# A change to a kernel

A Trainium2 kernel in Tile. Each change is traced through the code before it is run; then its result is given, and at the end why.

## The inputs

From the reference program:

~~~python
D_MODEL = 1024
BATCH = 1
SEQ = 1024
DEPTH = 2
DEC_BATCH = 1
DEC_SEQ = 32
PAST_LEN = 256
CHUNK = 64
N_MIXERS = 2
N_SGU_LAYERS = (DEPTH + 1) // 2
N_POOL_LAYERS = DEPTH // 2
D_SGU = 2 * D_MODEL
SGU_GROUPS = 8
SGU_GROUP_DIM = D_SGU // SGU_GROUPS
SGU_LEN = 128
POOL_WINDOWS = (2, 4, 8, 16)
POOL_GROUPS = len(POOL_WINDOWS)
POOL_GROUP_DIM = D_MODEL // POOL_GROUPS
POOL_MAX_W = max(POOL_WINDOWS)
POOL_STATE = POOL_MAX_W - 1
D_FF = 4 * D_MODEL
N_MOD = 6
EPS = 1e-6
kernel_name = "hybrid_sgu_pool_stream_encoder_step"
_drawn_inputs = setup_inputs
def setup_inputs(seed: int = 0) -> dict:
    key = jax.random.key(seed)
    ks = jax.random.split(key, 20)
    f32 = jnp.float32
    nrm = lambda k, shape, s=1.0: (jax.random.normal(k, shape, f32) * s)
    return {
        "x_prompt": nrm(ks[0], (BATCH, SEQ, D_MODEL)),
        "x_sample": nrm(ks[1], (DEC_BATCH, DEC_SEQ, D_MODEL)),
        "cache_pool": nrm(ks[2], (N_POOL_LAYERS, DEC_BATCH, POOL_STATE, D_MODEL)),
        "c_prompt": nrm(ks[3], (BATCH, D_MODEL)),
        "c_sample": nrm(ks[4], (DEC_BATCH, D_MODEL)),
        "g_norm": 1.0 + nrm(ks[5], (DEPTH, 4, D_MODEL), 0.05),
        "w_ada": nrm(ks[6], (DEPTH, D_MODEL, N_MOD * D_MODEL), 0.5 * D_MODEL ** -0.5),
        "b_ada": nrm(ks[7], (DEPTH, N_MOD * D_MODEL), 0.02),
        "sgu_w_in": nrm(ks[8], (N_SGU_LAYERS, D_MODEL, 2 * D_SGU), D_MODEL ** -0.5),
        "sgu_g_v": 1.0 + nrm(ks[9], (N_SGU_LAYERS, D_SGU), 0.05),
        "sgu_w_s": nrm(ks[10], (N_SGU_LAYERS, SGU_GROUPS, SGU_LEN, SGU_LEN), SGU_LEN ** -0.5),
        "sgu_b_s": 1.0 + nrm(ks[11], (N_SGU_LAYERS, SGU_GROUPS, SGU_LEN), 0.1),
        "sgu_w_out": nrm(ks[12], (N_SGU_LAYERS, D_SGU, D_MODEL), D_SGU ** -0.5),
        "pool_w_grp": nrm(ks[13], (N_POOL_LAYERS, POOL_GROUPS, POOL_GROUP_DIM, POOL_GROUP_DIM), POOL_GROUP_DIM ** -0.5),
        "pool_scale": 1.0 + nrm(ks[14], (N_POOL_LAYERS, D_MODEL), 0.1),
        "ffn_w_up": nrm(ks[15], (DEPTH, D_MODEL, D_FF), D_MODEL ** -0.5),
        "ffn_w_down": nrm(ks[16], (DEPTH, D_FF, D_MODEL), D_FF ** -0.5),
    }
def setup_inputs(seed=0):
    import zlib
    import numpy as np
    out = dict(_drawn_inputs(seed))
    spreads = {}
    factors = {}
    for name, (base, spread) in spreads.items():
        noise = np.random.default_rng([zlib.crc32(name.encode()), seed]).standard_normal(out[name].shape)
        drawn = base * np.exp(spread * noise) if base else spread * noise
        out[name] = __import__('jax').numpy.asarray(drawn.astype(out[name].dtype))
    for name, factor in factors.items():
        out[name] = (out[name] * factor).astype(out[name].dtype)
    return out
~~~

## The kernel

This version passes the check below. Parts that the changes do not touch are left out, as marked.

~~~python
from collections import deque
from contextlib import ExitStack
import concourse.bass as bass
import concourse.tile as tile
from concourse import mybir
from concourse.masks import make_identity
from concourse._compat import with_exitstack
F32 = mybir.dt.float32
F32R = mybir.dt.float32r
AF = mybir.ActivationFunctionType
ALU = mybir.AluOpType
AX = mybir.AxisListType
P = 128
D = 1024
KB = D // P
SEQ = 1024
DEC = 32
SGU = 2048
FF = 4096
EPS = 1e-6
HALO = 16
NV = 2
TILES = [(0, 384, 0), (384, 384, 0), (768, 256, DEC)]
NT = len(TILES)
W_SLOTS = 16
RAW_SLOTS = 3
WINDOWS = (2, 4, 8, 16)
@with_exitstack
def tile_stream_encoder_step(
# ... lines 30 to 38 left out
    b_ada,
    sgu_w_in,
    sgu_g_v,
    sgu_w_s,
    sgu_b_s,
    sgu_w_out,
    pool_w_grp,
    pool_scale,
# ... lines 47 to 51 left out
    state_sgu_sample,
    state_pool_sample,
):
    nc = tc.nc
    act = nc.scalar.activation
    mm = nc.tensor.matmul
    time = {"pe": 0.0, "dve": 0.0}
    def tick(us):
        time["pe"] += us
        time["dve"] = max(time["dve"], time["pe"] - 3.0)
    def on_dve(op, fixed, rate):
        def run(out, *args, **kw):
            n = 1
            for k in out.shape[1:]:
                n *= k
            time["dve"] += fixed + n / rate
            return op(out, *args, **kw)
        return run
    tt = on_dve(nc.vector.tensor_tensor, 0.16, 930.0)
    stt = on_dve(nc.vector.scalar_tensor_tensor, 0.16, 840.0)
    ts = on_dve(nc.vector.tensor_scalar, 0.1, 930.0)
    def pool(name, **kw):
        return ctx.enter_context(tc.tile_pool(name=name, bufs=1, reuse_waits="tile", **kw))
    const = pool("const")
    work = pool("work")
    psum = pool("psum", space=bass.MemoryType.PSUM)
    dram = pool("dram", space=bass.MemoryType.DRAM)
    ncol = [p + s for _, p, s in TILES]
    segs = [
        [(0, p, 0)] + ([(p, s, 1)] if s else []) for _, p, s in TILES
    ]
    hh = [None] * NT
    hl = [None] * NT
    hs = const.tile([P, KB, 2 * DEC], F32R, name="hs")
    acc = [const.tile([P, KB, HALO + n], F32, name=f"acc{t}") for t, n in enumerate(ncol)]
    xd = [dram.tile([P, KB, n], F32, name=f"xd{t}") for t, n in enumerate(ncol)]
    vd = dram.tile([SEQ + DEC, SGU], F32, name="vd")
    LAST = [(0, 0, P), (P, 0, P), (ncol[-1] - P, P - DEC, DEC)]
    xtd = dram.tile([P, len(LAST), D], F32, name="xtd")
    ident = const.tile([P, P], F32, name="ident")
    make_identity(nc, ident)
    onesr = const.tile([P, P], F32R, name="ones")
    one = work.tile([P, 384], F32, tag="c", bufs=3, name="one")
    nc.vector.memset(one[:, :P], 1.0)
    nc.vector.tensor_copy(onesr, one[:, :P])
    ones = onesr.bitcast(F32)
    pick = const.tile([P, 64], F32, name="pick")
    nc.vector.memset(pick, 0.0)
    nc.vector.memset(pick[:, 31:32], 1.0)
    inv = const.tile([P, 16], F32, name="inv")
    epsT = const.tile([P, 1], F32, name="eps")
    nc.vector.memset(epsT, EPS * D / P)
    eps1 = const.tile([P, 1], F32, name="eps1")
    nc.vector.memset(eps1, EPS)
    for i in range(16):
        nc.vector.memset(inv[:, i : i + 1], 1.0 / (i + 1))
    def A(t, kb, c0=0, w=None):
        w = ncol[t] - c0 if w is None else w
        return acc[t][:, kb, HALO + c0 : HALO + c0 + w]
    def room(part, t, name, dtype=F32):
        return work.tile([P, KB, ncol[t]], dtype, tag=f"h{part}{t}", bufs=1, name=name)
    def ps_up(name):
        return psum.tile([P, 512], F32, tag="pu", bufs=2, name=name)
    def ps_dn(name):
        return psum.tile([P, 512], F32, tag="pd", bufs=3, name=name)
    def ps_ms(name):
        return psum.tile([P, 512], F32, tag="pm", bufs=3, name=name)
    def t_m(name):
        return work.tile([P, 384], F32, tag="m", bufs=3, name=name)
    def t_c(name):
        return work.tile([P, 384], F32, tag="c", bufs=3, name=name)
    def t_st(name):
        return work.tile([P, 4], F32, tag="st", bufs=6, name=name)
    def t_x(name, shape):
        return work.tile(shape, F32, tag="x3", bufs=3, name=name)
    def t_raw(name):
        return work.tile([P, 1024], F32, tag="raw", bufs=RAW_SLOTS, name=name)
# ... lines 129 to 139 left out
    for i, parts in enumerate(rows):
        n = sum(k for _, k in parts)
        raw = t_m(f"row{i}")
# ... lines 143 to 152 left out
        v = const.tile([P, n], F32, name=f"vec{i}")
        nc.vector.tensor_copy(v, pt[:, :n])
        vecs.append(v)
        if i == 2:
            csil = const.tile([P, KB, NV], F32, name="csil")
            nc.vector.tensor_copy(csil, pt[:, 64:80].rearrange("p (v k) -> p k v", v=NV))
            csil32 = work.tile([P, NV, 256], F32, tag="aa", bufs=1, name="csil32").rearrange(
# ... lines 160 to 167 left out
    def g_of(l, f):
        return gT[:, (l * 4 + f) * 8 : (l * 4 + f) * 8 + 8]
    ssx = const.tile([P, 9], F32, name="ssx")
    nc.vector.memset(ssx, 1.0)
    mod = const.tile([P, 2, 48, NV], F32, name="mod")
    coef = const.tile([P, 2, 4, NV, 8], F32, name="coef")
    stream = []
    witem = {}
    def add_w(key, ap, shape):
        stream.append(("w", key, ap, shape))
    def add_ada(l, j):
        sl, q = j // 2, j % 2
        stream.append(
            (
                "ada",
                (l, sl, q),
                w_ada[l][q * 512 : (q + 1) * 512, sl * 256 : (sl + 1) * 256].rearrange(
                    "(k p) f -> p k f", p=P
                ),
                (4, 256),
            )
        )
    def add_x(b):
        if b < 8:
            ap = x_prompt[0, b * P : (b + 1) * P, :]
        else:
            ap = x_sample[0]
        stream.append(("x", b, ap, None))
    def v_item(p, q):
        return (
            ("v", p, q),
            sgu_w_in[0][q * 256 : (q + 1) * 256, SGU + p * 512 : SGU + (p + 1) * 512].rearrange(
                "(k p) f -> p k f", p=P
            ),
            (2, 512),
        )
    def w_vpiece(p):
        for q in range(4):
            add_w(*v_item(p, q))
    def w_group(g):
        for k in range(2):
            f = 2 * g + k
            add_w(
                ("u", g, k),
                sgu_w_in[0][:, f * P : (f + 1) * P].rearrange("(k p) f -> p k f", p=P),
                (8, P),
            )
        for q in range(2):
            add_w(
                ("o", g, q),
                sgu_w_out[0][g * 256 : (g + 1) * 256, q * 512 : (q + 1) * 512].rearrange(
                    "(k p) d -> p k d", p=P
                ),
                (2, 512),
            )
    def w_chunk(n):
        l, c, _ = passes[n]
        for j in range(4):
            f = 4 * c + j
            add_w(
                ("up", n, j),
                ffn_w_up[l][:, f * P : (f + 1) * P].rearrange("(k p) f -> p k f", p=P),
                (8, P),
            )
        for q in range(4):
            add_w(
                ("dn", n, q),
                ffn_w_down[l][c * 512 : (c + 1) * 512, q * 256 : (q + 1) * 256].rearrange(
                    "(j p) d -> p j d", p=P
                ),
                (4, 256),
            )
    every = list(range(NT))
    passes = [(0, c, every) for c in range(6)]
    passes += [(0, c, [t]) for t in every for c in (6, 7)]
    passes += [(1, c, [t]) for t in every for c in (0, 1)]
    passes += [(1, c, every) for c in range(2, 8)]
    rest = []
    def some_ada(n):
        for _ in range(min(n, len(rest))):
            add_ada(*rest.pop(0))
    for b in range(3):
        add_x(b)
    for q in range(4):
        if q == 3:
            for b in range(3, 6):
# ... lines 254 to 256 left out
        for p in range(2):
            add_w(*v_item(p, q))
    first_ada = len(stream)
    for b in range(6, 9):
        add_x(b)
    rest += [(0, j) for j in range(16, 48)]
    some_ada(10)
    for p in range(2, 4):
        w_vpiece(p)
        some_ada(8)
    for g in range(8):
        w_group(g)
        if g > 0:
            some_ada(2)
    some_ada(99)
    rest += [(1, j) for j in (*range(8, 16), *range(8), *range(16, 48))]
    for n in range(len(passes)):
        w_chunk(n)
        if n > 0:
            some_ada(10)
    some_ada(99)
    worder = [s[1] for s in stream if s[0] == "w"]
    wpos = {k: i for i, k in enumerate(worder)}
    wdone = set()
    raws = {}
    loads = {}
    state = {"issued": 0, "next": 0, "raw": 0}
    deferred = []
    def in_raw(k):
        return not (stream[k][0] == "ada" and k < first_ada)
    def issue():
        while state["issued"] < len(stream):
            k = state["issued"]
            kind, key, ap, shape = stream[k]
            if in_raw(k):
                if state["raw"] == RAW_SLOTS:
                    return
                state["raw"] += 1
                r = t_raw(f"raw{k}")
            else:
                r = work.tile([P, 1024], F32, tag="W", bufs=W_SLOTS, name=f"raw{k}")
            if kind == "x":
                nr = P if key < 8 else DEC
                i = nc.sync.dma_start(r[:nr, :], ap)
            else:
                i = nc.sync.dma_start(r.rearrange("p (a b) -> p a b", a=shape[0]), ap)
            raws[k] = r
            loads[key] = i.ins
            state["issued"] += 1
    def do_w(key, r):
        wh = work.tile([P, 1024], F32R, tag="W", bufs=W_SLOTS, name="wh_" + "_".join(map(str, key)))
        wl = work.tile([P, 1024], F32R, tag="W", bufs=W_SLOTS, name="wl_" + "_".join(map(str, key)))
        act(out=wh, in_=r, func=AF.Copy)
        tt(out=wl, in0=r, in1=wh.bitcast(F32), op=ALU.subtract)
        witem[key] = (wh, wl)
# ... lines 312 to 318 left out
        slot = {1: (0, 0), 2: (1, 1), 4: (2, 2), 5: (3, 3)}.get(which)
# ... lines 320 to 348 left out
        def fold():
            pb = ps_ms(f"adat{l}_{sl}")
            for h in range(2):
                nc.tensor.transpose(pb[:, h * P : (h + 1) * P], s[:, h * P : (h + 1) * P], ident)
            red = t_st(f"adar{l}_{sl}")
            nc.vector.tensor_reduce(
                out=red.rearrange("p (h m) -> p h m", h=2),
                in_=pb[:, :256].rearrange("p (h c m) -> p h m c", h=2, c=4)[:, :, 0:NV, :],
                op=ALU.add,
                axis=AX.X,
            )
            ada_finish(l, sl, red.rearrange("p (s h m) -> p s h m", s=1, h=2))
        deferred.append(fold)
    def do_ada(l, sl, q, r):
        if q == 0:
            ada_acc[0] = work.tile([P, NV, 256], F32, tag="aa", bufs=1, name=f"aa{l}_{sl}")
        aa = ada_acc[0]
# ... lines 366 to 395 left out
            def fold2():
                pb = ps_ms(f"adat{l}_{sl}")
                nc.tensor.transpose(pb[:, :P], s[:, :P], ident)
                ada_finish(
                    l,
                    sl - 3,
                    pb[:, :P].rearrange("p (v h m) -> p m h v", v=NV, h=2)[:, 0:4],
                )
            deferred.append(fold2)
        deferred.append(fold)
    def run_deferred():
        for _ in range(len(deferred)):
            deferred.pop(0)()
# ... lines 409 to 419 left out
        for half in range(2):
# ... lines 421 to 430 left out
    def stream_ready():
        k = state["next"]
        if k >= len(stream):
            return False
        if stream[k][0] == "w":
            i = wpos[stream[k][1]] - W_SLOTS // 2
            return i < 0 or worder[i] in wdone
        return True
    def stream_step():
        k = state["next"]
        kind, key, ap, shape = stream[k]
        issue()
        run_deferred()
        r = raws.pop(k)
        if kind == "w":
            do_w(key, r)
        elif kind == "ada":
            (do_ada_pe if k < first_ada else do_ada)(*key, r)
        else:
            do_x(key, r)
        state["next"] += 1
        if in_raw(k):
            state["raw"] -= 1
        issue()
    def need_w(key):
        while key not in witem:
            assert stream_ready(), key
            stream_step()
        return witem[key]
    def need_ada(l, which):
        k = max(i for i, s in enumerate(stream) if s[0] == "ada" and s[1] == (l, which * 4 + 3, 1))
        while state["next"] <= k:
            assert stream_ready()
            stream_step()
        run_deferred()
        run_deferred()
    def w_finish(key):
        wdone.add(key)
    fillers = deque()
    sticky = []
    turn = [0]
    gates = {}
    def pull(force=False):
        def open_(f):
            return force or gates.get(f[0], 0.0) <= time["pe"]
        if sticky:
            f = sticky[-1]
            if not open_(f):
                return False
            sticky.pop()
        else:
            ready = [f for f in list(fillers)[:2] if open_(f)]
            if not ready:
                return False
            turn[0] += 1
            f = ready[-1 if turn[0] % 3 == 2 else 0]
        try:
            step = next(f[1])
        except StopIteration:
            fillers.remove(f)
            return True
        if step is True:
            sticky.append(f)
        elif step is not False:
            gates[f[0]] = max(time["pe"], time["dve"]) + step
        return True
    def weave(streams=1):
        if streams:
            n = 0
            run_deferred()
            while n < streams and stream_ready():
                stream_step()
                n += 1
        while time["dve"] < time["pe"] and fillers:
            if not pull():
                break
    def finish(tag):
        while any(f[0] == tag for f in fillers):
            pull(True)
    def spread(t, ss, tag, out, dg):
        npr, nsm = TILES[t][1], TILES[t][2]
        blk = [(c * P, P) for c in range(npr // P)] + ([(npr, nsm)] if nsm else [])
        nb = len(blk)
        ms, r0, q = t_st(f"ms_{tag}"), t_st(f"r0_{tag}"), t_st(f"q_{tag}")
        ts(ms[:, :nb], ss[:, :nb], 1.0 / D, EPS, op0=ALU.mult, op1=ALU.add)
        act(out=r0[:, :nb], in_=ms[:, :nb], func=AF.Sqrt)
        nc.vector.reciprocal(out=r0[:, :nb], in_=r0[:, :nb])
        tt(out=q[:, :nb], in0=r0[:, :nb], in1=r0[:, :nb], op=ALU.mult)
        stt(out=q[:, :nb], in0=q[:, :nb], scalar=-0.5, in1=ms[:, :nb], op0=ALU.mult, op1=ALU.mult)
# ... lines 520 to 528 left out
    class Stat:
        def __init__(self, t, tag, split=True):
            self.t, self.tag, self.n, self.split = t, tag, ncol[t], split
        def square(self, k, src=None):
            if k == 0:
                self.sq = room("l", self.t, f"sq_{self.tag}")
            sq = self.sq
            w = 1 if src is None else 2
            act(
                out=sq[:, k, :] if w == 1 else sq[:, k : k + 2, :],
                in_=A(self.t, k) if w == 1 else src,
                func=AF.Square,
            )
            if w == 1:
                for j in [k - 1] if k < 7 else [6, 7]:
                    if j > 0:
                        tt(out=sq[:, 0, :], in0=sq[:, 0, :], in1=sq[:, j, :], op=ALU.add)
            else:
                for j in [k - 2] if k < 6 else [4, 6]:
                    if j > 0:
                        tt(out=sq[:, 0:2, :], in0=sq[:, 0:2, :], in1=sq[:, j : j + 2, :], op=ALU.add)
                if k == 6:
                    tt(out=sq[:, 0, :], in0=sq[:, 0, :], in1=sq[:, 1, :], op=ALU.add)
            if k + w == KB and self.split:
                self.parts = [
                    work.tile([P, 384], F32R, tag=g, bufs=3, name=f"s{g}_{self.tag}") for g in "cm"
                ]
                a, b = (x[:, : self.n] for x in self.parts)
                act(out=a, in_=sq[:, 0, :], func=AF.Identity, bias=epsT)
                stt(
                    out=b,
                    in0=sq[:, 0, :],
                    scalar=epsT,
                    in1=a.bitcast(F32),
                    op0=ALU.add,
                    op1=ALU.subtract,
                )
        def finish(self, out):
            n = self.n
            yield 1.2
            pn = ps_ms(f"pn_{self.tag}")
            for i, x in enumerate(self.parts):
                mm(pn[:, :n], onesr, x[:, :n], start=i == 0, stop=i == 1)
            tick(0.4)
            q = t_m(f"q_{self.tag}")[:, :n]
            r = work.tile([P, 384], F32, tag="rr", bufs=2, name=f"r_{self.tag}")[:, :n]
            act(out=r, in_=pn[:, :n], func=AF.Abs_reciprocal_sqrt, scale=1.0 / D)
            act(out=q, in_=r, func=AF.Square)
            yield 2.5
            stt(out=q, in0=pn[:, :n], scalar=-0.5 / D, in1=q, op0=ALU.mult, op1=ALU.mult)
            stt(out=r, in0=q, scalar=1.5, in1=r, op0=ALU.add, op1=ALU.mult)
            out.append(r)
            yield False
# ... lines 582 to 585 left out
        def load(k2):
            xos[k2] = t_x(f"xo_{tag}_{k2}", [P, 2, n])
            nc.sync.dma_start(xos[k2], xd[t][:, 2 * k2 : 2 * k2 + 2, :])
# ... lines 589 to 592 left out
        for half in range(2):
# ... lines 594 to 616 left out
    def modulate(st, l, cf, sh, keep=False):
        t = st.t
        got = []
        yield from st.finish(got)
        yield from apply(t, l, cf, sh, got[0])
    def apply(t, l, cf, sh, r, keep=False):
        hh[t] = room("h", t, f"hh{l}_{cf}_{t}", F32R)
        hl[t] = room("l", t, f"hl{l}_{cf}_{t}", F32R)
        for k in range(KB):
            for c0, w, v in segs[t]:
# ... lines 627 to 638 left out
                stt(
                    out=hl[t][:, k, c0 : c0 + w],
                    in0=a,
                    scalar=b,
                    in1=hh[t][:, k, c0 : c0 + w].bitcast(F32),
                    op0=ALU.add,
                    op1=ALU.subtract,
                )
            yield False
    def first_norm(t):
        n = ncol[t]
        nb = 3
        cp = t_c(f"r_h0_{t}")
        got = []
        yield from spread(t, ssx[:, 3 * t : 3 * t + nb], f"h0_{t}", got, cp)
        act(out=cp[:, :n], in_=got[0][:, :n], func=AF.Copy)
        yield "statistics"
        yield from apply(t, 0, 0, 0, cp, keep=True)
    def products(ps, n, terms):
        last = len(terms) - 1
        tick(3 * len(terms) * (0.004 + n / 2265.0))
        for i, (wh, wl, rh, rl) in enumerate(terms):
            mm(ps[:, :n], wh, rh, start=i == 0, stop=False)
            mm(ps[:, :n], wh, rl, start=False, stop=False)
            mm(ps[:, :n], wl, rh, start=False, stop=i == last)
    ssqv = const.tile([P, 9, 4], F32, name="ssqv")
    nc.vector.memset(ssqv, 1.0)
    def v_mm(ps, p, b, ks):
        if b < 8:
            t, c0, m = min(b // 3, 2), (b - 3 * min(b // 3, 2)) * P, P
        else:
            t, c0, m = 2, 256, DEC
        for k in ks:
            wh, wl = need_w(("v", p, k // 2))
            o = (k % 2) * 512
            if b == 8:
                a = hs[:, k, :]
                tick(0.46)
                mm(ps[: 2 * m, :], a, wh[:, o : o + 512], start=k == 0, stop=False)
                mm(ps[: 2 * m, :], a, wl[:, o : o + 512], start=False, stop=k == KB - 1)
                if k % 2 == 1:
                    w_finish(("v", p, k // 2))
                continue
            tick(0.69)
            a_h = hh[t][:, k, c0 : c0 + m]
            a_l = hl[t][:, k, c0 : c0 + m]
            mm(ps[:m, :], a_h, wh[:, o : o + 512], start=k == 0, stop=False)
            mm(ps[:m, :], a_h, wl[:, o : o + 512], start=False, stop=False)
            mm(ps[:m, :], a_l, wh[:, o : o + 512], start=False, stop=k == KB - 1)
    def v_end(ps, p, b):
        m = P if b < 8 else DEC
        vt = t_x(f"vt{p}_{b}", [P, 512])
        z = ps
        if b == 8:
            act(out=vt[:m, :], in_=ps[m : 2 * m, :], func=AF.Copy)
            tt(out=vt[:m, :], in0=vt[:m, :], in1=ps[:m, :], op=ALU.add)
            z = vt
        act(out=vt[:m, :], in_=z[:m, :], func=AF.Gelu_apprx_tanh)
        act(out=ps[:m, :], in_=vt[:m, :], func=AF.Square, accum_out=ssqv[:m, b, p : p + 1])
        nc.sync.dma_start(vd[b * P : b * P + m, p * 512 : (p + 1) * 512], vt[:m, :])
    def statistics(h):
        while next(h) != "statistics":
            pass
    def stream_to(kind, key):
        k = max(i for i, s in enumerate(stream) if s[0] == kind and s[1] == key)
        while state["next"] <= k:
            stream_step()
        run_deferred()
    early = [(0, 0), (0, 1), (0, 2), (1, 0), (1, 1)]
    early_ps = [(ps_dn if i < 3 else ps_up)(f"pv{p}_{b}") for i, (p, b) in enumerate(early)]
    h0, h1, h2 = (first_norm(t) for t in range(NT))
    stream_to("x", 2)
    statistics(h0)
    stream_to("ada", (0, 0, 1))
    for q in range(4):
        stream_to("w", ("v", 0, q))
        next(h0)
        stream_to("w", ("v", 1, q))
        next(h0)
        if q < 2:
            stream_to("ada", (0, q + 1, 1))
# ... lines 720 to 726 left out
        for ps, (p, b) in zip(early_ps, early):
            v_mm(ps, p, b, (2 * q, 2 * q + 1))
    for h in (h0, h1):
        for _ in h:
            pass
    for ps, (p, b) in zip(early_ps, early):
        v_end(ps, p, b)
    for _ in h2:
        pass
    nc.vector.tensor_copy(hs[:, :, 0:DEC], hh[NT - 1][:, :, 256 : 256 + DEC])
    nc.vector.tensor_copy(hs[:, :, DEC:], hl[NT - 1][:, :, 256 : 256 + DEC])
    rv = const.tile([P, 9], F32, name="rv")
    rms = const.tile([P, 9, 2], F32, name="rms")
    def v_rms(t):
        c = slice(3 * t, 3 * t + 3)
        x, m, q = rv[:, c], rms[:, c, 0], rms[:, c, 1]
        nc.vector.tensor_reduce(out=x, in_=ssqv[:, c, :], op=ALU.add, axis=AX.X)
        ts(m, x, 1.0 / SGU, EPS, op0=ALU.mult, op1=ALU.add)
        act(out=x, in_=m, func=AF.Sqrt)
        nc.vector.reciprocal(out=x, in_=x)
        tt(out=q, in0=x, in1=x, op=ALU.mult)
        stt(out=q, in0=q, scalar=-0.5, in1=m, op0=ALU.mult, op1=ALU.mult)
        stt(out=x, in0=q, scalar=1.5, in1=x, op0=ALU.add, op1=ALU.mult)
# ... lines 750 to 752 left out
    for p, b in v_order:
        ps = ps_dn(f"pv{p}_{b}")
        v_mm(ps, p, b, range(KB))
        v_end(ps, p, b)
        if p == 2 and b < NT:
            with tc.issue_after(loads[("v", 2, 3)]):
                nc.sync.dma_start(xd[b], acc[b][:, :, HALO:])
        if p == 3 and b % 3 == 2:
            v_rms(b // 3)
        weave()
    def sgu_state():
        for q in range(4):
            vs = t_x(f"vst{q}", [P, 512])
            nc.sync.dma_start(vs[:DEC, :], vd[SEQ : SEQ + DEC, q * 512 : (q + 1) * 512])
            gb = t_x(f"gvb{q}", [P, 512])
            nc.sync.dma_start(
                gb[:DEC, :], sgu_g_v[0, q * 512 : (q + 1) * 512].partition_broadcast(DEC)
            )
            stt(
                out=vs[:DEC, :],
                in0=vs[:DEC, :],
                scalar=rv[:DEC, 8:9],
                in1=gb[:DEC, :],
                op0=ALU.mult,
                op1=ALU.mult,
            )
            nc.sync.dma_start(state_sgu_sample[0, 0, :, q * 512 : (q + 1) * 512], vs[:DEC, :])
            yield False
    fillers.append(("state", sgu_state()))
    pending = []
    def flush():
        while pending:
            pending.pop(0)()
    def t_hid(kind, name):
        return work.tile([P, 384], F32R, tag="h" + kind, bufs=5 if kind == "h" else 4, name=name)
    def split(dst_hi, dst_lo, src, n):
        act(out=dst_hi[:, :n], in_=src[:, :n], func=AF.Copy)
        tt(out=dst_lo[:, :n], in0=src[:, :n], in1=dst_hi[:, :n].bitcast(F32), op=ALU.subtract)
    def accumulate(t, d, ps, first):
        n = ncol[t]
        if first:
            act(out=A(t, d), in_=ps[:, :n], func=AF.Copy)
        else:
            tt(out=A(t, d), in0=A(t, d), in1=ps[:, :n], op=ALU.add)
    def up_terms(wkey, t):
        wh, wl = need_w(wkey)
        return [
            (wh[:, k * P : (k + 1) * P], wl[:, k * P : (k + 1) * P], hh[t][:, k, :], hl[t][:, k, :])
            for k in range(KB)
        ]
    sgu_stack = ExitStack()
    sgu = sgu_stack.enter_context(tc.tile_pool(name="sgu", bufs=1, reuse_waits="tile"))
    def sgu_group(g):
        raw = sgu.tile([P, P], F32, tag="ws", bufs=1, name=f"ws{g}")
        nc.sync.dma_start(raw, sgu_w_s[0, g])
        bb = sgu.tile([P, P], F32, tag="bs", bufs=2, name=f"bs{g}")
        nc.sync.dma_start(bb, sgu_b_s[0, g].partition_broadcast(P))
        pt = ps_ms(f"wsT{g}")
        nc.tensor.transpose(pt[:, :P], raw, ident)
        wt = sgu.tile([P, P], F32, tag="wt", bufs=2, name=f"wt{g}")
        nc.vector.tensor_copy(wt, pt[:, :P])
        nc.vector.memset(wt[64:P, 0:64], 0.0)
        return wt, bb
    def sgu_item(g, t, wt, bb, after):
        n = ncol[t]
        col0, npr, nsm = TILES[t]
        nch = npr // P
        vl = t_x(f"vl{g}_{t}", [P, 3, 256])
        nc.sync.dma_start(
            vl[:, :nch, :],
            vd[col0 : col0 + npr, g * 256 : (g + 1) * 256].rearrange("(c p) d -> p c d", p=P),
        )
        if nsm:
            nc.sync.dma_start(vl[:nsm, nch, :], vd[SEQ : SEQ + nsm, g * 256 : (g + 1) * 256])
        wr = t_m(f"wr{g}_{t}")
        for c in range(nch):
            b = col0 // P + c
            ts(wr[:, c * P : (c + 1) * P], wt, rv[:, b : b + 1], None, op0=ALU.mult)
        if nsm:
            ts(wr[:nsm, npr : npr + nsm], wt[:nsm, :nsm], rv[:nsm, 8:9], None, op0=ALU.mult)
        hid = []
        def up(k):
            f = 2 * g + k
            ps = ps_up(f"pu{g}_{t}_{k}")
            products(ps, n, up_terms(("u", g, k), t))
            if t == NT - 1:
                w_finish(("u", g, k))
            u = t_m(f"u{g}_{t}_{k}")
            act(out=u[:, :n], in_=ps[:, :n], func=AF.Gelu_apprx_tanh)
            sp = ps_up(f"psp{g}_{t}_{k}")
            tick(0.24 * nch + 0.2)
            for c in range(nch):
                mm(
                    sp[:, c * P : (c + 1) * P],
                    vl[:, c, k * P : (k + 1) * P],
                    wr[:, c * P : (c + 1) * P],
                    start=True,
                    stop=True,
                )
            if nsm:
                mm(
                    sp[:, npr : npr + nsm],
                    vl[:nsm, nch, k * P : (k + 1) * P],
                    wr[:nsm, npr : npr + nsm],
                    start=True,
                    stop=True,
                )
            s = t_m(f"s{g}_{t}_{k}")
            stt(
                out=s[:, :npr].rearrange("p (c j) -> p c j", j=P),
                in0=sp[:, :npr].rearrange("p (c j) -> p c j", j=P),
                scalar=gvT[:, f : f + 1],
                in1=bb.unsqueeze(1).broadcast_to([P, nch, P]),
                op0=ALU.mult,
                op1=ALU.add,
            )
            if nsm:
                stt(
                    out=s[:, npr : npr + nsm],
                    in0=sp[:, npr : npr + nsm],
                    scalar=gvT[:, f : f + 1],
                    in1=bb[:, :nsm],
                    op0=ALU.mult,
                    op1=ALU.add,
                )
            tt(out=s[:, :n], in0=s[:, :n], in1=u[:, :n], op=ALU.mult)
            a, b = t_hid("h", f"ush{g}_{t}_{k}"), t_hid("l", f"usl{g}_{t}_{k}")
            split(a, b, s, n)
            hid.append((a, b))
        def down():
            for d in range(KB):
                ps = ps_dn(f"po{g}_{t}_{d}")
                wh, wl = need_w(("o", g, d // 4))
                terms = []
                for k in range(2):
                    o = k * 512 + (d % 4) * P
                    a, b = hid[k]
                    terms.append((wh[:, o : o + P], wl[:, o : o + P], a[:, :n], b[:, :n]))
                products(ps, n, terms)
                accumulate(t, d, ps, g == 0)
                if d == 0 and after is not None:
                    st = Stat(t, f"rs_{t}")
                if after is not None:
                    st.square(d)
                if t == NT - 1 and d % 4 == 3:
                    w_finish(("o", g, d // 4))
                weave(d % 2)
            if after is not None:
                after(st)
        up(0)
        weave()
        flush()
        up(1)
        weave()
        pending.append(down)
    def ffn_item(p, t, after):
        l, c, tiles = passes[p]
        last = t == tiles[-1]
        n = ncol[t]
        hid = []
        def up(j):
            ps = ps_up(f"pf{l}_{c}_{t}_{j}")
            products(ps, n, up_terms(("up", p, j), t))
            if last:
                w_finish(("up", p, j))
            r = t_m(f"r{l}_{c}_{t}_{j}")
            act(out=r[:, :n], in_=ps[:, :n], func=AF.Relu)
            a, b = t_hid("h", f"fh{l}_{c}_{t}_{j}"), t_hid("l", f"fl{l}_{c}_{t}_{j}")
            act(out=r[:, :n], in_=r[:, :n], func=AF.Square)
            split(a, b, r, n)
            hid.append((a, b))
        def down():
            for d in range(KB):
                ps = ps_dn(f"pg{l}_{c}_{t}_{d}")
                wh, wl = need_w(("dn", p, d // 2))
                terms = []
                for j in range(4):
                    o = j * 256 + (d % 2) * P
                    a, b = hid[j]
                    terms.append((wh[:, o : o + P], wl[:, o : o + P], a[:, :n], b[:, :n]))
                products(ps, n, terms)
                accumulate(t, d, ps, c == 0)
                if d == 0 and after is not None:
                    st = Stat(t, f"rf{l}_{t}", l == 0 or t < NT - 1)
                if after is not None:
                    st.square(d)
                    if l == 1 and t == NT - 1:
                        scale_last(d)
                        if d > 0:
                            turn_last(d - 1)
                if last and d % 2 == 1:
                    w_finish(("dn", p, d // 2))
                weave(d % 2)
            if after is not None:
                after(st)
        for j in range(4):
            up(j)
            weave()
            if j == 0:
                flush()
        pending.append(down)
    last_ps = {}
    def scale_last(d):
        t = NT - 1
        if d == 0:
            last_ps["x"] = room("h", 0, "xlast").rearrange("p k n -> p (k n)").rearrange(
                "p (b d) -> p b d", d=D
            )
            for i, (_, r0, nr) in enumerate(LAST):
                nc.sync.dma_start(last_ps["x"][r0 : r0 + nr, i, :], xtd[r0 : r0 + nr, i, :])
        for c0, w, v in segs[t]:
            a = A(t, d, c0, w)
            act(out=a, in_=a, func=AF.Copy, scale=coef[:, 1, 3, v, d : d + 1])
    def turn_last(d):
        half = d // 4
        for i, (c0, _, _) in enumerate(LAST):
            if d % 4 == 0:
                take = ps_up if half == 0 and i < 2 else (ps_ms if half == 0 or i < 2 else ps_dn)
                last_ps[(i, half)] = take(f"yT{i}_{half}")
            nc.tensor.transpose(
                last_ps[(i, half)][:, (d % 4) * P : (d % 4 + 1) * P], A(NT - 1, d, c0, P), ident
            )
    def mix_to_ffn(st, l):
        t = st.t
        out = []
        need_ada(l, 2)
        yield from residual(st, l, 1, f"r1_{l}_{t}", out)
        if l == 1 and t == NT - 1:
            yield 0.5
            for i, (c0, r0, nr) in enumerate(LAST):
                for half in range(2):
                    pt = ps_ms(f"xt{i}_{half}")
                    tick(0.5)
                    for k in range(4):
                        nc.tensor.transpose(
                            pt[:, k * P : (k + 1) * P], A(t, 4 * half + k, c0, P), ident
                        )
                    xt = t_x(f"xt{i}_{half}", [P, 512])
                    act(out=xt[r0 : r0 + nr, :], in_=pt[r0 : r0 + nr, :], func=AF.Copy)
                    d = slice(half * 512, half * 512 + 512)
                    nc.sync.dma_start(xtd[r0 : r0 + nr, i, d], xt[r0 : r0 + nr, :])
                    yield False
        need_ada(l, 4)
        yield from modulate(out[0], l, 2, 3)
    def to_ffn0(st):
        fillers.append((f"ffn0_{st.t}", mix_to_ffn(st, 0)))
    groups = {}
    u_order = [(g, t) for g in range(6) for t in range(NT)]
    u_order += [(g, t) for t in range(NT) for g in (6, 7)]
    for g, t in u_order:
        if t == 0:
            groups[g] = sgu_group(g)
        sgu_item(g, t, *groups[g], to_ffn0 if g == 7 else None)
    sgu_stack.close()
    late = pool("late")
    pool_ext = {}
    def to_pool(st):
        t = st.t
        n = ncol[t]
        npr, nsm = TILES[t][1], TILES[t][2]
        def run():
            need_ada(0, 5)
# ... lines 1015 to 1019 left out
            r = got[0]
            if nsm:
                ext = t_m("ext")
                pool_ext["e"] = ext.rearrange("p (k c) -> p k c", k=KB)
                for half in range(2):
                    cr = t_x(f"cache{half}", [P, 512])
                    nc.sync.dma_start(cr[:15, :], cache_pool[0, 0, :, half * 512 : (half + 1) * 512])
                    pt = ps_ms(f"cacheT{half}")
                    for i in range(4):
# ... lines 1029 to 1031 left out
                        )
                    nc.vector.tensor_copy(
                        pool_ext["e"][:, half * 4 : half * 4 + 4, 1:16],
                        pt[:, :64].rearrange("p (a b) -> p a b", a=4)[:, :, 0:15],
                    )
                nc.vector.memset(pool_ext["e"][:, :, 0:1], 0.0)
                yield False
            for k in range(KB):
# ... lines 1040 to 1128 left out
            for g in range(4):
                yield 0.5
                tick(8 * (0.01 + n / 1220.0))
                if g % 2 == 0:
                    wg = work.tile([P, 2, 256], F32, tag="aa", bufs=1, name=f"wg{t}_{g}")
                else:
                    wg = late.tile([P, 2, 256], F32, tag="wg", bufs=1, name=f"wg{t}_{g}")
                nc.sync.dma_start(wg, pool_w_grp[0, g].rearrange("(k p) d -> p k d", p=P))
                pss = []
                for e in range(2):
                    ps = ps_dn(f"pp{t}_{g}_{e}")
                    for k in range(2):
                        mm(ps[:, :n], wg[:, k, e * P : (e + 1) * P], A(t, 2 * g + k), start=k == 0, stop=k == 1)
                    pss.append(ps)
                for e in range(2):
                    d = 2 * g + e
                    act(out=A(t, d), in_=pss[e][:, :n], func=AF.Copy, scale=pscale[:, d : d + 1])
                    sp.square(d)
            yield from mix_to_ffn(sp, 1)
        fillers.append((f"ffn1_{t}", run()))
    def run_ffn(l, after):
        for p, (pl, c, tiles) in enumerate(passes):
            if pl != l:
                continue
            for t in tiles:
                if c == 0:
                    finish(f"ffn{l}_{t}")
                ffn_item(p, t, after if c == 7 else None)
    run_ffn(0, to_pool)
    def to_out(st):
        t = st.t
        col0, npr, nsm = TILES[t]
        blocks = [
            (c * P, P, y_prompt[0, col0 + c * P : col0 + (c + 1) * P, :]) for c in range(npr // P)
        ]
        if nsm:
            blocks.append((npr, nsm, y_sample[0]))
        def last():
            turn_last(KB - 1)
            pn = ps_dn("pn_last")
            nb = len(LAST)
            for i, (c0, _, _) in enumerate(LAST):
                mm(
                    pn[:, 2 * i : 2 * i + 2],
# ... lines 1173 to 1179 left out
            act(out=r, in_=sums, func=AF.Abs_reciprocal_sqrt, bias=eps1, scale=1.0 / D)
            ts(ms, sums, 1.0 / D, EPS, op0=ALU.mult, op1=ALU.add)
            tt(out=q, in0=r, in1=r, op=ALU.mult)
            stt(out=q, in0=q, scalar=-0.5, in1=ms, op0=ALU.mult, op1=ALU.mult)
            stt(out=r, in0=q, scalar=1.5, in1=r, op0=ALU.add, op1=ALU.mult)
            xt = last_ps["x"]
            dsts = [dst for _, _, dst in blocks]
            for i, (_, r0, nr) in enumerate(LAST):
                rows = slice(r0, r0 + nr)
                for half in range(2):
# ... lines 1190 to 1200 left out
        def run():
            need_ada(1, 5)
            if t == NT - 1:
                yield from last()
                return
            yield from residual(st, 1, 3, f"r2_1_{t}", [], store=False, stat=False)
            yield 0.5
            for c0, w, dst in blocks:
                tick(1.0)
                yo = t_raw(f"yo{t}_{c0}")
                for half in range(2):
                    pt = ps_ms(f"yT{t}_{c0}_{half}")
                    for i in range(4):
                        nc.tensor.transpose(pt[:w, i * P : (i + 1) * P], A(t, half * 4 + i, c0, w), ident)
                    act(out=yo[:w, half * 512 : (half + 1) * 512], in_=pt[:w, :], func=AF.Copy)
                nc.sync.dma_start(dst, yo[:w, :])
                yield False
# ... lines 1218 to 1222 left out
_INS = [
# ... lines 1224 to 1227 left out
_OUTS = [
# ... lines 1229 to 1234 left out
def kernel(**inputs):
# ... lines 1236 to 1244 left out
    for name in _INS:
        a = _np.ascontiguousarray(inputs[name])
        arrays[f"in_{name}_dram"] = a
        args.append(
            nc.dram_tensor(
# ... lines 1250 to 1252 left out
    for i, (shape, dtype) in enumerate(_OUTS):
        dt = _mybir.dt.from_np(_np.dtype(dtype))
        args.append(nc.dram_tensor(f"out_{i}_dram", shape, dt, kind="ExternalOutput").ap())
# ... lines 1256 to 1260 left out
~~~

## The check

Each version is built for the chip and then run in the instruction-level simulator with its race detector on. The run must end, and the outputs must be finite and agree with the reference within bounds. A version can fail by a data race, a semaphore race, a deadlock, NaN or inf, wrong values, a read of memory that it has not written, or a refusal by the build. The simulator fills memory that was never written with NaN and refuses most reads of bytes that still belong to an earlier tile. Tile gives a tile its slot at its first write; tiles of one tag take their slots in the order in which the code first writes them, while other ready work may be reordered; a deadlock over slots is found when the kernel is built.

## Change 1, to the kernel above

~~~diff
--- before.py
+++ after.py
@@ -58,7 +58,7 @@
     time = {"pe": 0.0, "dve": 0.0}
     def tick(us):
         time["pe"] += us
-        time["dve"] = max(time["dve"], time["pe"] - 3.0)
+        time["dve"] = max(time["dve"], time["pe"] - 4.0)
     def on_dve(op, fixed, rate):
         def run(out, *args, **kw):
             n = 1
@@ -82,7 +82,6 @@
     ]
     hh = [None] * NT
     hl = [None] * NT
-    hs = const.tile([P, KB, 2 * DEC], F32R, name="hs")
     acc = [const.tile([P, KB, HALO + n], F32, name=f"acc{t}") for t, n in enumerate(ncol)]
     xd = [dram.tile([P, KB, n], F32, name=f"xd{t}") for t, n in enumerate(ncol)]
     vd = dram.tile([SEQ + DEC, SGU], F32, name="vd")
@@ -204,22 +203,24 @@
     def w_vpiece(p):
         for q in range(4):
             add_w(*v_item(p, q))
-    def w_group(g):
-        for k in range(2):
-            f = 2 * g + k
-            add_w(
-                ("u", g, k),
-                sgu_w_in[0][:, f * P : (f + 1) * P].rearrange("(k p) f -> p k f", p=P),
-                (8, P),
-            )
+    def w_groups(gs):
+        for g in gs:
+            for k in range(2):
+                f = 2 * g + k
+                add_w(
+                    ("u", g, k),
+                    sgu_w_in[0][:, f * P : (f + 1) * P].rearrange("(k p) f -> p k f", p=P),
+                    (8, P),
+                )
         for q in range(2):
-            add_w(
-                ("o", g, q),
-                sgu_w_out[0][g * 256 : (g + 1) * 256, q * 512 : (q + 1) * 512].rearrange(
-                    "(k p) d -> p k d", p=P
-                ),
-                (2, 512),
-            )
+            for g in gs:
+                add_w(
+                    ("o", g, q),
+                    sgu_w_out[0][g * 256 : (g + 1) * 256, q * 512 : (q + 1) * 512].rearrange(
+                        "(k p) d -> p k d", p=P
+                    ),
+                    (2, 512),
+                )
     def w_chunk(n):
         l, c, _ = passes[n]
         for j in range(4):
@@ -238,10 +239,11 @@
                 (4, 256),
             )
     every = list(range(NT))
-    passes = [(0, c, every) for c in range(6)]
-    passes += [(0, c, [t]) for t in every for c in (6, 7)]
-    passes += [(1, c, [t]) for t in every for c in (0, 1)]
-    passes += [(1, c, every) for c in range(2, 8)]
+    passes = [(0, c, [t]) for t in every for c in (0, 1)]
+    passes += [(0, c, every) for c in range(2, 5)]
+    passes += [(0, c, [t]) for t in every for c in (5, 6, 7)]
+    passes += [(1, c, [t]) for t in every for c in (0, 1, 2)]
+    passes += [(1, c, every) for c in range(3, 8)]
     rest = []
     def some_ada(n):
         for _ in range(min(n, len(rest))):
@@ -264,16 +266,17 @@
     for p in range(2, 4):
         w_vpiece(p)
         some_ada(8)
-    for g in range(8):
-        w_group(g)
-        if g > 0:
-            some_ada(2)
-    some_ada(99)
     rest += [(1, j) for j in (*range(8, 16), *range(8), *range(16, 48))]
+    groups = [(g, g + 1) for g in range(0, 8, 2)]
+    for i, gs in enumerate(groups):
+        w_groups(gs)
+        if i < 3:
+            some_ada((0, 12, 12)[i])
+    wide = [n for n, (l, _, tiles) in enumerate(passes) if len(tiles) > 1]
     for n in range(len(passes)):
         w_chunk(n)
-        if n > 0:
-            some_ada(10)
+        if n in wide:
+            some_ada(9 if passes[n][0] == 0 else 2)
     some_ada(99)
     worder = [s[1] for s in stream if s[0] == "w"]
     wpos = {k: i for i, k in enumerate(worder)}
@@ -468,7 +471,6 @@
         wdone.add(key)
     fillers = deque()
     sticky = []
-    turn = [0]
     gates = {}
     def pull(force=False):
         def open_(f):
@@ -479,11 +481,9 @@
                 return False
             sticky.pop()
         else:
-            ready = [f for f in list(fillers)[:2] if open_(f)]
-            if not ready:
+            f = next((f for f in list(fillers)[:2] if open_(f)), None)
+            if f is None:
                 return False
-            turn[0] += 1
-            f = ready[-1 if turn[0] % 3 == 2 else 0]
         try:
             step = next(f[1])
         except StopIteration:
@@ -672,7 +672,7 @@
             wh, wl = need_w(("v", p, k // 2))
             o = (k % 2) * 512
             if b == 8:
-                a = hs[:, k, :]
+                a = hs[k // 4][:, k % 4, :]
                 tick(0.46)
                 mm(ps[: 2 * m, :], a, wh[:, o : o + 512], start=k == 0, stop=False)
                 mm(ps[: 2 * m, :], a, wl[:, o : o + 512], start=False, stop=k == KB - 1)
@@ -733,8 +733,15 @@
         v_end(ps, p, b)
     for _ in h2:
         pass
-    nc.vector.tensor_copy(hs[:, :, 0:DEC], hh[NT - 1][:, :, 256 : 256 + DEC])
-    nc.vector.tensor_copy(hs[:, :, DEC:], hl[NT - 1][:, :, 256 : 256 + DEC])
+    hs = []
+    for half in range(2):
+        x = work.tile([P, 384], F32R, tag="rr", bufs=2, name=f"hs{half}")[:, : 8 * DEC].rearrange(
+            "p (k n) -> p k n", k=4
+        )
+        ks = slice(4 * half, 4 * half + 4)
+        nc.vector.tensor_copy(x[:, :, 0:DEC], hh[NT - 1][:, ks, 256 : 256 + DEC])
+        nc.vector.tensor_copy(x[:, :, DEC:], hl[NT - 1][:, ks, 256 : 256 + DEC])
+        hs.append(x)
     rv = const.tile([P, 9], F32, name="rv")
     rms = const.tile([P, 9, 2], F32, name="rms")
     def v_rms(t):
@@ -803,36 +810,44 @@
     sgu_stack = ExitStack()
     sgu = sgu_stack.enter_context(tc.tile_pool(name="sgu", bufs=1, reuse_waits="tile"))
     def sgu_group(g):
-        raw = sgu.tile([P, P], F32, tag="ws", bufs=1, name=f"ws{g}")
+        raw = sgu.tile([P, P], F32, tag="ws", bufs=2, name=f"ws{g}")
         nc.sync.dma_start(raw, sgu_w_s[0, g])
-        bb = sgu.tile([P, P], F32, tag="bs", bufs=2, name=f"bs{g}")
+        bb = sgu.tile([P, P], F32, tag="bs", bufs=3, name=f"bs{g}")
         nc.sync.dma_start(bb, sgu_b_s[0, g].partition_broadcast(P))
         pt = ps_ms(f"wsT{g}")
         nc.tensor.transpose(pt[:, :P], raw, ident)
-        wt = sgu.tile([P, P], F32, tag="wt", bufs=2, name=f"wt{g}")
+        wt = sgu.tile([P, P], F32, tag="wt", bufs=3, name=f"wt{g}")
         nc.vector.tensor_copy(wt, pt[:, :P])
         nc.vector.memset(wt[64:P, 0:64], 0.0)
         return wt, bb
-    def sgu_item(g, t, wt, bb, after):
+    def sgu_item(gs, t, mix, after):
         n = ncol[t]
         col0, npr, nsm = TILES[t]
         nch = npr // P
-        vl = t_x(f"vl{g}_{t}", [P, 3, 256])
-        nc.sync.dma_start(
-            vl[:, :nch, :],
-            vd[col0 : col0 + npr, g * 256 : (g + 1) * 256].rearrange("(c p) d -> p c d", p=P),
-        )
-        if nsm:
-            nc.sync.dma_start(vl[:nsm, nch, :], vd[SEQ : SEQ + nsm, g * 256 : (g + 1) * 256])
-        wr = t_m(f"wr{g}_{t}")
-        for c in range(nch):
-            b = col0 // P + c
-            ts(wr[:, c * P : (c + 1) * P], wt, rv[:, b : b + 1], None, op0=ALU.mult)
-        if nsm:
-            ts(wr[:nsm, npr : npr + nsm], wt[:nsm, :nsm], rv[:nsm, 8:9], None, op0=ALU.mult)
         hid = []
-        def up(k):
+        vls, wrs = {}, {}
+        def inputs(g):
+            wt, _ = mix[g]
+            vl = vls[g] = t_x(f"vl{g}_{t}", [P, 3, 256])
+            nc.sync.dma_start(
+                vl[:, :nch, :],
+                vd[col0 : col0 + npr, g * 256 : (g + 1) * 256].rearrange("(c p) d -> p c d", p=P),
+            )
+            if nsm:
+                nc.sync.dma_start(
+                    vl[:nsm, nch, :], vd[SEQ : SEQ + nsm, g * 256 : (g + 1) * 256]
+                )
+            wr = wrs[g] = t_m(f"wr{g}_{t}")
+            for c in range(nch):
+                b = col0 // P + c
+                ts(wr[:, c * P : (c + 1) * P], wt, rv[:, b : b + 1], None, op0=ALU.mult)
+            if nsm:
+                ts(wr[:nsm, npr : npr + nsm], wt[:nsm, :nsm], rv[:nsm, 8:9], None, op0=ALU.mult)
+        def up(g, k):
             f = 2 * g + k
+            if k == 0:
+                inputs(g)
+            vl, wr, bb = vls[g], wrs[g], mix[g][1]
             ps = ps_up(f"pu{g}_{t}_{k}")
             products(ps, n, up_terms(("u", g, k), t))
             if t == NT - 1:
@@ -881,29 +896,29 @@
             hid.append((a, b))
         def down():
             for d in range(KB):
-                ps = ps_dn(f"po{g}_{t}_{d}")
-                wh, wl = need_w(("o", g, d // 4))
+                ps = ps_dn(f"po{gs[0]}_{t}_{d}")
                 terms = []
-                for k in range(2):
-                    o = k * 512 + (d % 4) * P
-                    a, b = hid[k]
+                for j, (a, b) in enumerate(hid):
+                    wh, wl = need_w(("o", gs[j // 2], d // 4))
+                    o = (j % 2) * 512 + (d % 4) * P
                     terms.append((wh[:, o : o + P], wl[:, o : o + P], a[:, :n], b[:, :n]))
                 products(ps, n, terms)
-                accumulate(t, d, ps, g == 0)
+                accumulate(t, d, ps, gs[0] == 0)
                 if d == 0 and after is not None:
                     st = Stat(t, f"rs_{t}")
                 if after is not None:
                     st.square(d)
                 if t == NT - 1 and d % 4 == 3:
-                    w_finish(("o", g, d // 4))
+                    for g in gs:
+                        w_finish(("o", g, d // 4))
                 weave(d % 2)
             if after is not None:
                 after(st)
-        up(0)
-        weave()
-        flush()
-        up(1)
-        weave()
+        for j in range(4):
+            up(gs[j // 2], j % 2)
+            weave()
+            if j == 0:
+                flush()
         pending.append(down)
     def ffn_item(p, t, after):
         l, c, tiles = passes[p]
@@ -996,13 +1011,10 @@
         yield from modulate(out[0], l, 2, 3)
     def to_ffn0(st):
         fillers.append((f"ffn0_{st.t}", mix_to_ffn(st, 0)))
-    groups = {}
-    u_order = [(g, t) for g in range(6) for t in range(NT)]
-    u_order += [(g, t) for t in range(NT) for g in (6, 7)]
-    for g, t in u_order:
-        if t == 0:
-            groups[g] = sgu_group(g)
-        sgu_item(g, t, *groups[g], to_ffn0 if g == 7 else None)
+    for gs in groups:
+        mix = {g: sgu_group(g) for g in gs}
+        for t in range(NT):
+            sgu_item(gs, t, mix, to_ffn0 if gs == groups[-1] else None)
     sgu_stack.close()
     late = pool("late")
     pool_ext = {}
@@ -1152,6 +1164,7 @@
                 continue
             for t in tiles:
                 if c == 0:
+                    flush()
                     finish(f"ffn{l}_{t}")
                 ffn_item(p, t, after if c == 7 else None)
     run_ffn(0, to_pool)
~~~

### Trace

1. Hunks in order.
 - `tick`: the clamp goes from 3.0 to 4.0. This is a Python pacing value only.
 - `hs` leaves pool `const` (8·64·4 = 2048 bytes per partition) and returns as two `work` tiles of tag "rr".
 - `w_group` becomes `w_groups`: stream order is u of both groups, then o by q and then by group.
 - `passes` is reordered, with more single-tile passes.
 - `some_ada` calls: the counts are now 0, 12, 12, then 9 or 2 after wide passes only. Layer 1 items join `rest` before the groups.
 - `pull`: the turn counter is removed.
 - `v_mm` indexes `hs[k // 4][:, k % 4, :]`.
 - `sgu_group`: tag "ws" has 2 slots, "bs" 3, "wt" 3.
 - `sgu_item` handles two groups, so `hid` holds four pairs; `down` has four terms.
 - `run_ffn`: a `flush()` precedes `finish` when c is 0.

2. `hs`. Does the reshaped view fit? `[:, : 8 * DEC]` is 256 columns; k=4 gives n=64, which is 2·DEC. The copies fill 0:32 and 32:64 from `ks` 0..3 and 4..7. For k=7 the read is `hs[1][:, 3, :]`, written before. The early list holds only b = 0, 1 and 2, so the name is not read before `hs = []` binds it. The other printed "rr" user is `Stat.finish`, first reached through `to_ffn0`, after the v loop. Whether `spread` uses "rr" is partly left out, but `for _ in h2` is exhausted before `hs` is written. This closes.

3. SGU weights against `W_SLOTS // 2` = 8. With positions relative to pair 0, u(0,0), u(0,1), u(1,0), u(1,1) are 0..3 and the o items are 4..7.
 - First trip, t=0: the four `up` calls need 0..3, whose predecessors are v items finished at b == 8.
 - t=1: `up(0, 0)`, then `flush()` runs the down of t=0, needing 4..7. Their predecessors are the last v items.
 - t=2 finishes 0..3 as it goes.
 - Pair 1, t=0: position 8 needs 0, done. `flush` then runs the down of t=2 of pair 0, finishing 4..7. Positions 9..11 need 1..3, done. At t=1, positions 12..15 need 4..7, done.
 The last pair repeats this, and the first FFN pass finds its predecessors finished after the added `flush()`. `assert stream_ready()` holds here.

4. `sgu_group` slots. Pair 1 asks for wt2 and wt3 while wt0 and wt1 exist. wt2 takes the third slot; wt3 takes wt0's, whose last reads are in `inputs(0)` for t=2, already written in the code. `down` reads neither wt nor bb. The added sgu space is 512·3 = 1536 bytes, less than the 2048 freed. No fault.

5. `hid` with four pairs. Tag "hl" has 4 slots, and the next item's `up(0)` writes a fifth before `flush` writes the down that frees one. Is that a cycle? The fifth low half waits for the last reader of the first, a matmul in the earlier down at d=7. That down needs `ps_dn` slots freed by `accumulate` on VectorE. Those operations do not depend on the fifth low half, and ready work may be reordered ahead of it. `ffn_item` has this same four-pair shape with the same tags. What the SGU adds is `wr` in tag "m", held along with `s`; the products of the down need no "m". No closed cycle shows in the printed lines.

6. The ada stream, counted by hand.
 - `rest` starts with 32 items (0, 16..47). `some_ada(10)`, then 8, then 8, leaves 6.
 - Layer 1 adds 48 in the order 8..15, 0..7, 16..47, giving 54.
 - Groups take 0, 12, 12. Six are layer 0, 18 are layer 1: 8..15, 0..7, 16, 17. Left are 18..47, 30 items.
 - Passes: n = 0..5 narrow, 6..8 wide in layer 0, 9..17 narrow, 18..26 narrow in layer 1, 27..31 wide.
 - n=6 takes 18..26, n=7 takes 27..35, n=8 takes 36..44. Left are 45, 46, 47: n=27 takes 45 and 46, n=28 takes 47.

7. Are the needed modulations in time? `need_ada(1, 4)` wants j=39, behind n=8, before the pool stage. `need_ada(1, 5)` wants j=47, behind n=28, before the last pass. Their asserts do not trip on these counts. Timing of data closes.

8. Does an odd count matter? `add_ada` gives `sl, q = j // 2, j % 2`. j=44 is (sl 22, q 0) and j=45 is (sl 22, q 1). `do_ada` does `if q == 0: ada_acc[0] = work.tile([P, NV, 256], F32, tag="aa", bufs=1, ...)` and then `aa = ada_acc[0]` for both halves. So the accumulator of sl 22 lives from the q=0 item behind pass 8 to the q=1 item behind pass 27's weights. The rest of `do_ada` is left out, but keeping the tile in `ada_acc` has no purpose unless q=1 uses it.
 The split at 26/27 spans only passes 6 and 7, with no other "aa" user there.

9. Who else takes tag "aa" in that interval? In `to_pool`, for g = 0 and 2: `wg = work.tile([P, 2, 256], F32, tag="aa", bufs=1, ...)`, filled by `nc.sync.dma_start(wg, ...)`. The filler is added after c == 7 of layer 0 (n = 11, 14, 17), and `finish(f"ffn{l}_{t}")` forces it before c == 0 of layer 1 (n = 18, 21, 24). All six "aa" uses by `wg` therefore fall between passes 8 and 27.
 Could j=45 be reached earlier? It sits after `w_chunk(27)`. The last weight there requires the last weight of pass 26 in `wdone`, set in the down of pass 26, t=2. That comes after `finish("ffn1_2")`. So in the code, j=45 always follows every `wg`.
 In the earlier version layer 1's 48 items went 10 per pass from n=1, ending at n=5, before any pool filler; no accumulator crossed a `wg`.

10. Consequence. "aa" has one slot. The accumulator of sl 22 takes it at its first write (j=44). It is released after its last access, at j=45 or its fold. The first `wg` write waits for that release. j=45 follows weights whose slots and raw buffers are freed only as earlier passes run. Pass 18 reads `hh[0]`, derived from `acc[0]` after the pool products, which read `wg`. Passes 18..26 must free W slots before pass 27's weights can be converted, and j=45's raw load, third-slot tag "raw", follows those in order. So `wg` waits for j=45 and j=45 waits for `wg`. Reordering cannot break it, since every link is data or slot order.

11. Remaining places. Dropping `turn` only alters filler order. The `flush()` before `finish` runs the down that registers the filler, so `finish` sees it. `groups` is now a list, and the later loop uses it as such.

12. Weighing. Weight positions, `hs` and the sgu slots close. The one fault is the "aa" slot held across the pool stage by the odd split 27 + 3; it holds on every schedule and should be found as a slot cycle when the kernel is built. A refusal for another reason or a stale-tile read is less likely, because the slot waits come before any run. The forecast is a deadlock.

Verdict before the run: it deadlocks (chance of passing: 5 in 100).

### Result

The version deadlocked.

~~~text
DeadlockException: Deadlock detected!
Tile wg0_3_13299 (needed by I-13300, InstDMACopy from kernel.py::1148) is waiting for a slot of tag 'wg' of pool 'late' (bufs=1); all of that tag's slots are held by wg0_1_12934.
Tile wg0_0_12876 (needed by I-12877, InstDMACopy from kernel.py::1148) is waiting for a slot of tag 'aa' of pool 'work' (bufs=1); all of that tag's slots are held by aa1_22_10385.
Tile fl0_6_2_0_12924 (needed by I-12927, InstTensorTensor from kernel.py::68) is waiting for a slot of tag 'hl' of pool 'work' (bufs=4); all of that tag's slots are held by fl0_5_2_0_12585, fl0_5_2_1_12790, fl0_5_2_2_12828, fl0_5_2_3_12866.
Tile fh0_6_2_1_13149 (needed by I-13152, InstActivation from kernel.py::796) is waiting for a slot of tag 'hh' of pool 'work' (bufs=5); all of that tag's slots are held by fh0_5_2_0_12584, fh0_5_2_1_12789, fh0_5_2_2_12827, fh0_5_2_3_12865, fh0_6_2_0_12923.
Tile wh_up_17_0_13154 (needed by I-13156, InstActivation from kernel.py::312) is waiting for a slot of tag 'W' of pool 'work' (bufs=16); all of that tag's slots are held by wh_dn_15_0_12632, wh_dn_15_1_12672, wh_dn_15_2_12713, wh_dn_15_3_12756, wh_dn_16_0_12988, wh_dn_16_1_13025, wh_dn_16_2_13082, wh_dn_16_3_13116, wl_dn_15_0_12633, wl_dn_15_1_12673, wl_dn_15_2_12714, wl_dn_15_3_12757, wl_dn_16_0_12989, wl_dn_16_1_13026, wl_dn_16_2_13083, wl_dn_16_3_13117.
Tile raw289_13158 (needed by I-13159, InstDMACopy from kernel.py::305) is waiting for a slot of tag 'raw' of pool 'work' (bufs=3); all of that tag's slots are held by raw286_13029, raw287_13086, raw288_13120.
Tile sm_r2_0_1x_13206 (needed by I-13208, InstTensorScalarPtr from kernel.py::68) is waiting for a slot of tag 'm' of pool 'work' (bufs=3); all of that tag's slots are held by r0_6_2_0_12921, r0_6_2_1_13147, r0_6_2_2_13187.
[cut]
~~~

## Trying a fix

Step 10 found it: wg0_0 waits for tag 'aa', held by aa1_22, the sl 22 accumulator of j=44 behind pass 8; j=45 comes behind pass 27. The 9 splits that pair, so the cure is an even count. The printed message is cut.

~~~diff
--- before.py
+++ after.py
@@ -277,5 +277,5 @@
         w_chunk(n)
         if n in wide:
-            some_ada(9 if passes[n][0] == 0 else 2)
+            some_ada(8 if passes[n][0] == 0 else 2)
     some_ada(99)
     worder = [s[1] for s in stream if s[0] == "w"]
~~~

Passes 6, 7 and 8 now take 18..25, 26..33 and 34..41; passes 27, 28 and 29 take 42..47 in pairs. No "aa" accumulator spans a wg. No tile grows. The main risk is a slot cycle in layer 1 or the output stage that the first deadlock hid. Chance of passing: 83 in 100.

The patched version passed the check.

The run confirms that even counts end the slot wait and that no second fault stood behind it for the check; the patched version was not run on a chip. The patch cures the fault. It gives up three items behind passes 6 to 8: 24 go there instead of 27, and six instead of three follow in layer 1. The same line could take 10 instead, which puts the last ada item behind pass 8; that was not run.

## Why change 1 failed

The rule that decides the case is that a tag with one slot serves its tiles in the order of their first writes in the code, and the slot passes on only after the last access of its holder. Its order of first writes comes from the check's description, and the one slot from the code's `bufs=1`. When another user of the tag comes between the two stream items that share an accumulator, its first write waits for the second item. The build deadlocks where the second item in turn depends on that user, as j=45 does on `wg`. In the passing kernel the layer 1 items went in even batches that ended before any pool filler, which protected these lines.

On a chip. The build stops while the instructions are being ordered, so no program exists and nothing reaches a chip.

The trace in hindsight. Steps 6 to 10 decided it. Two details are false. Step 5 has "freed by `accumulate` on VectorE": for the first pair `accumulate` uses `act`, on ScalarE. Step 11 says that the added `flush()` runs the down that registers the filler for `finish`: before pass 0 that down registers `ffn0_2`, while `finish` asks for `ffn0_0`, which the `flush()` in the item of t=1 had already registered; its conclusion, that `finish` sees the filler, holds. Step 10 follows the chain through passes 18..26; the message shows it already stuck at the weights of pass 17. Step 8 rested on the left-out rest of `do_ada` for the q=1 use of the accumulator; the held slot supports it. On the "hl" slots of step 5, the message shows them held by the low halves of pass 15, so those of the SGU items had all been released. The patched version passes with four slots, so that entry was a consequence of the first wait.

To carry over. When a change re-batches a stream whose items come in pairs sharing a one-slot tile, count the items up to each batch boundary. Where a pair is split across another user of that tag, check that nothing the second item needs, data or slot, waits for that user; keeping pairs whole avoids the question.
